# A change to a kernel

A Trainium2 kernel in raw Bass. Each change is traced through the code before it is run; then its result is given, and at the end why.

## The inputs

From the reference program:

~~~python
D_MODEL = 2048
BATCH = 1
SEQ = 256
DEPTH = 2
N_MIXERS = 3
EPS = 1e-6
SB_HEADS = 16
SB_HEAD_DIM = D_MODEL // SB_HEADS
SB_BLOCK = 128
GM_WIDTH = D_MODEL
GM_GROUPS = 16
GM_GROUP_DIM = GM_WIDTH // GM_GROUPS
GM_CHUNK = 128
RET_HEADS = 8
RET_QK_DIM = D_MODEL // RET_HEADS
RET_V_DIM = 2 * D_MODEL // RET_HEADS
RET_CHUNK = 128
ROPE_BASE = 10000.0
D_FF = -(-8 * D_MODEL // (3 * 256)) * 256
kernel_name = "hybrid_sb_gmlp_retention_trunk"
_drawn_inputs = setup_inputs
def setup_inputs(seed: int = 0) -> dict:
    key = jax.random.key(seed)
    ks = jax.random.split(key, 20)
    D, f32 = D_MODEL, jnp.float32
    n_sb = len(range(0, DEPTH, N_MIXERS))
    n_gm = len(range(1, DEPTH, N_MIXERS))
    n_ret = len(range(2, DEPTH, N_MIXERS))
    def w(k, shape, fan_in):
        return jax.random.normal(k, shape, f32) * (fan_in ** -0.5)
    def gain(k, shape):
        return 1.0 + 0.02 * jax.random.normal(k, shape, f32)
    return {
        "x": jax.random.normal(ks[0], (BATCH, SEQ, D), f32),
        "sb_norm": gain(ks[1], (n_sb, D)),
        "sb_w_qkv": w(ks[2], (n_sb, D, 3 * D), D),
        "sb_w_o": w(ks[3], (n_sb, D, D), D),
        "gm_norm": gain(ks[4], (n_gm, D)),
        "gm_w_in": w(ks[5], (n_gm, D, 2 * GM_WIDTH), D),
        "gm_v_norm": gain(ks[6], (n_gm, GM_WIDTH)),
        "gm_w_s": w(ks[7], (n_gm, GM_GROUPS, GM_CHUNK, GM_CHUNK), GM_CHUNK),
        "gm_b_s": 1.0 + 0.1 * jax.random.normal(ks[8], (n_gm, GM_GROUPS, GM_CHUNK), f32),
        "gm_w_o": w(ks[9], (n_gm, GM_WIDTH, D), GM_WIDTH),
        "ret_norm": gain(ks[10], (n_ret, D)),
        "ret_w_qkvg": w(ks[11], (n_ret, D, 6 * D), D),
        "ret_gn": gain(ks[12], (n_ret, 2 * D)),
        "ret_w_o": w(ks[13], (n_ret, 2 * D, D), 2 * D),
        "ffn_norm": gain(ks[14], (DEPTH, D)),
        "ffn_w_gate_up": w(ks[15], (DEPTH, D, 2 * D_FF), D),
        "ffn_w_down": w(ks[16], (DEPTH, D_FF, D), D_FF),
        "final_norm": gain(ks[17], (D,)),
    }
def setup_inputs(seed=0):
    import zlib
    import numpy as np
    out = dict(_drawn_inputs(seed))
    spreads = {}
    factors = {'sb_norm': 3.363,
     'gm_norm': 4.231,
     'gm_v_norm': 24.365,
     'ffn_norm': 3.083,
     'final_norm': 7.972,
     'gm_b_s': 2.741}
    for name, (base, spread) in spreads.items():
        noise = np.random.default_rng([zlib.crc32(name.encode()), seed]).standard_normal(out[name].shape)
        drawn = base * np.exp(spread * noise) if base else spread * noise
        out[name] = __import__('jax').numpy.asarray(drawn.astype(out[name].dtype))
    for name, factor in factors.items():
        out[name] = (out[name] * factor).astype(out[name].dtype)
    return out
~~~

## The kernel

This version passes the check below. Parts that the changes do not touch are left out, as marked.

~~~python
import concourse.bass as bass
from concourse import mybir
from contextlib import ExitStack
def hybrid_trunk(nc, x, sb_norm, sb_w_qkv, sb_w_o, gm_norm, gm_w_in, gm_v_norm, gm_w_s, gm_b_s, gm_w_o,
                 ffn_norm, ffn_w_gate_up, ffn_w_down, final_norm, out):
    f32 = mybir.dt.float32
    f32r = mybir.dt.float32r
    bf16 = mybir.dt.bfloat16
    ALU = mybir.AluOpType
    ACT = mybir.ActivationFunctionType
    AX = mybir.AxisListType
    P = 128
    Q = 32
    S, D = x.shape
    RT = S // P
    F = ffn_w_down.shape[1]
    CH = 512
    KD = D // P
    KF = F // P
    ND = D // CH
    NF = F // CH
    TC = CH // P
    HEADS, DH = 16, D // 16
    HG = TC
    EPS = 1e-6
    SB_SCALE = float(DH) ** -0.5
    RING = 4
    LEAD = 3
    KP = 2
    PD = KD // KP
    PF = KF // KP
    assert PD % RING == 0 and 2 * PF % RING == 0
    AT_QKV = 0
    AT_SBO = AT_QKV + 3 * ND * PD
    AT_UP = [AT_SBO + ND * PD, 0]
    AT_DOWN = [AT_UP[0] + 2 * NF * PD, 0]
    AT_GMI = AT_DOWN[0] + ND * PF
    AT_GMO = AT_GMI + 2 * ND * PD
    AT_UP[1] = AT_GMO + ND * PD
    AT_DOWN[1] = AT_UP[1] + 2 * NF * PD
    PIECES = AT_DOWN[1] + ND * PF
    LATE = PD - TC // KP
    PAIR = [(c, p) for ps in (range(LATE), range(LATE, PD)) for c in range(2) for p in ps]
    SBO_PAIR = [(c, p) for c in range(2) for p in range(LATE)] + [(c, p) for p in range(LATE, PD) for c in range(2)]
    def half(v):
        return v % 2
    ctx = ExitStack()
    with ctx:
        def sb(name, shape, dt=f32):
            return ctx.enter_context(nc.sbuf_tensor(name, shape, dt))
        def sem(name):
            return ctx.enter_context(nc.semaphore(name))
# ... lines 53 to 61 left out
        ident = sb("ident", [P, P])
# ... lines 63 to 79 left out
        HB = KF * S * 4
        def at(name, offset, shape, dt=f32):
            return nc.alloc_sbuf_tensor_at(name, shape, dt, offset=R0 + offset)
        hid_hi = at("hid_hi", 0, [P, KF, S], f32r)
        hid_lo = at("hid_lo", HB, [P, KF, S], f32r)
        rows_first = at("rows_first", 0, [KD, P])
        FREE = KD * S * 4
        CB = RT * CH * 4
        q_s = at("q_s", FREE, [P, RT, CH])
        k_s = at("k_s", FREE + CB, [P, RT, CH])
        v_hi = at("v_hi", FREE + 2 * CB, [P, RT, CH], f32r)
        qT_hi = at("qT_hi", FREE + 3 * CB, [P, HG, S], f32r)
        kT_hi = at("kT_hi", FREE + 4 * CB, [P, HG, S], f32r)
        v_lo = at("v_lo", HB + FREE + 2 * CB, [P, RT, CH], f32r)
        qT_lo = at("qT_lo", HB + FREE + 3 * CB, [P, HG, S], f32r)
        kT_lo = at("kT_lo", HB + FREE + 4 * CB, [P, HG, S], f32r)
        ZW = 3 * P
        ZB = ZW * 4
        keep = at("keep", FREE + 5 * CB, [P, ZW])
        take = at("take", FREE + 5 * CB + ZB, [P, ZW])
        prob = at("prob", FREE + 5 * CB + 2 * ZB, [P, ZW])
        probT_hi = at("probT_hi", FREE + 5 * CB + 3 * ZB, [P, ZW], f32r)
        probT_lo = at("probT_lo", HB + FREE + 5 * CB, [P, ZW], f32r)
        left = at("left", FREE + 5 * CB + 4 * ZB, [P, ZW + 2])
        q_t = at("q_t", HB + FREE, [P, HG, S])
        k_t = at("k_t", HB + FREE + CB, [P, HG, S])
        vn = at("vn", HB + FREE, [P, RT, D])
        wsT = at("wsT", HB + FREE + RT * D * 4, [P, KD, P])
        ws_raw = at("ws_raw", FREE, [P, KD, P])
        u_s = at("u_s", FREE + KD * P * 4, [P, RT, CH])
        ws_cur = at("ws_cur", FREE + KD * P * 4 + CB, [P, TC, P])
        acc = ctx.enter_context(nc.psum_tensor("acc", [P, 2 * RT * CH], f32))
        tp = [ctx.enter_context(nc.psum_tensor(f"tp{i}", [P, TC * S], f32)) for i in range(2)]
        raw_loaded = [sem(f"raw_loaded{i}") for i in range(RING)]
        hi_ready, lo_ready, used = sem("hi_ready"), sem("lo_ready"), sem("used")
        consts_filled, consts_ready = sem("consts_filled"), sem("consts_ready")
        first_loaded, rows_loaded = sem("first_loaded"), sem("rows_loaded")
        rows_turned, cols_ready = sem("rows_turned"), sem("cols_ready")
        x_loaded = [sem(f"x_loaded{c}") for c in range(ND)]
        x0_rest_loaded, w0_half_loaded = sem("x0_rest_loaded"), sem("w0_half_loaded")
        half_hi, half_lo, warm_filled = sem("half_hi"), sem("half_lo"), sem("warm_filled")
        n_turned = [sem(f"n{m}_turned") for m in range(4)]
        n_hi = [sem(f"n{m}_hi") for m in range(4)]
        n_lo = [sem(f"n{m}_lo") for m in range(4)]
        n_sq = [sem(f"n{m}_sq") for m in range(5)]
        n_step, n_total, n_rstd = ({m: sem(f"n{m}_{what}") for m in (0, 1, 2, 3, 5)}
                                   for what in ("step", "total", "rstd"))
        q_out, k_out, v_high, v_out = sem("q_out"), sem("k_out"), sem("v_high"), sem("v_out")
        qk_turned, qkT_high, qkT_ready = sem("qk_turned"), sem("qkT_high"), sem("qkT_ready")
        z_ready, sig_ready = sem("z_ready"), sem("sig_ready")
        scan_ready, prod_ready, prob_ready = sem("scan_ready"), sem("prod_ready"), sem("prob_ready")
        pT_turned, pT_high, pT_ready = sem("pT_turned"), sem("pT_high"), sem("pT_ready")
        o_ready, o_hi, o_lo = sem("o_ready"), sem("o_hi"), sem("o_lo")
        res_ready = [sem(f"res_ready{i}") for i in range(4)]
        gate_ready = [sem(f"gate_ready{i}") for i in range(2)]
        f_res = [sem(f"f_res{i}") for i in range(2)]
        f_turned = [sem(f"f_turned{i}") for i in range(2)]
        f_hi = [sem(f"f_hi{i}") for i in range(2)]
        f_lo = [sem(f"f_lo{i}") for i in range(2)]
        vgain_loaded, fgain_loaded, ws_loaded = sem("vgain_loaded"), sem("fgain_loaded"), sem("ws_loaded")
        ws_turned, wsT_ready, gelu_ready, stats_ready = (sem("ws_turned"), sem("wsT_ready"), sem("gelu_ready"),
                                                         sem("stats_ready"))
        vn_step, vn_ready, ws_cur_ready, mixed_ready = (sem("vn_step"), sem("vn_ready"), sem("ws_cur_ready"),
                                                        sem("mixed_ready"))
        y_ready, y_turned, y_hi, y_lo = sem("y_ready"), sem("y_turned"), sem("y_hi"), sem("y_lo")
        first_rows = sem("first_rows")
        gained, total_r = sem("gained"), [sem("total_r0"), sem("total_r1")]
        step_r, rstd_r = [sem("step_r0"), sem("step_r1")], [sem("rstd_r0"), sem("rstd_r1")]
        out_r0, out_act, out_dve, stored = sem("out_r0"), sem("out_act"), sem("out_dve"), sem("stored")
        block = ctx.enter_context(nc.Block())
        def fills(base, it, per, p):
            return base // RING + it * (per // RING) + p // RING + 1
        def acc_at(chunk, rt):
            return acc[:, bass.ds(half(chunk) * (RT * CH) + rt * CH, CH)]
        def acc_both(chunk):
            return acc[:, bass.ds(half(chunk) * (RT * CH), RT * CH)].rearrange("p (r n) -> p r n", r=RT)
        def tile(t, k):
            return t[:, bass.ds(k, 1), :].rearrange("p k t -> p (k t)")
        @block.sync
        def _(sp):
            def load_x(cs, done):
                sp.dma_start(h[:, :, cs], x[:, cs].rearrange("(r p) n -> p r n", p=P)).then_inc(done, 16)
            def load(base, it, per, p, src, k0):
                if not (base == 0 and isinstance(it, int) and it == 0 and p < RING):
                    sp.wait_ge(lo_ready, base + it * per + p - RING + 1)
                sp.dma_start(raw[:, p % RING], src[:, k0:k0 + KP, :]).then_inc(raw_loaded[p % RING], 16)
            qkv = sb_w_qkv[0].rearrange("(k p) n -> p k n", p=P)
            def qkv_body(j, first):
                for sec in range(3):
                    src = qkv[:, :, bass.ds(j * CH + sec * D, CH)]
                    for p in range(PD):
                        if first and sec == 0 and p == 0:
                            sp.dma_start(raw[:, 0, 0:KP // 2], src[:, 0:KP // 2, :]).then_inc(w0_half_loaded, 16)
                            load_x(slice(0, CH // 2), x_loaded[0])
                            sp.dma_start(raw[:, 0, KP // 2:KP], src[:, KP // 2:KP, :]).then_inc(raw_loaded[0], 16)
                            load_x(slice(CH // 2, CH), x0_rest_loaded)
                            continue
                        if first and sec == 0 and 2 <= p < ND + 1:
                            load_x(slice((p - 1) * CH, p * CH), x_loaded[p - 1])
                        load(AT_QKV, j, 3 * PD, sec * PD + p, src, p * KP)
            def square(base, w, first=0):
                src = w.rearrange("(k p) n -> p k n", p=P)
                with sp.Fori(first, w.shape[1] // CH) as c:
                    for p in range(PD):
                        load(base, c, PD, p, src[:, :, bass.ds(c * CH, CH)], p * KP)
# ... lines 185 to 210 left out
            for sec in range(2):
                with sp.Fori(2 * (1 - sec), ND) as c:
                    for p in range(PD):
                        load(AT_GMI + sec * ND * PD, c, PD, p, w_in[:, :, bass.ds(c * CH + (1 - sec) * D, CH)], p * KP)
            square(AT_GMO, gm_w_o[0])
            ffn(1)
            o = out.rearrange("(r p) n -> p r n", p=P)
            for done, r, cs in ((out_r0, 0, slice(0, D)), (out_dve, 1, slice(0, D // 2)),
                                (out_act, 1, slice(D // 2, D))):
                sp.wait_ge(done, 1)
                sp.dma_start(o[:, r, cs], h[:, r, cs]).then_inc(stored, 16)
            sp.wait_ge(stored, 16 * 3)
        @block.gpsimd
        def _(pool):
            for t, v in ((ident[:, :], 0.0), (below[:, :], 1.0), (upto[:, :], 1.0), (stop[:, :], 1.0),
                         (minus_half[:, :], -0.5), (left[:, ZW:ZW + 2], 1.0)):
                nc.gpsimd.memset(t, v).then_inc(consts_filled, 1)
            pool.wait_ge(consts_filled, 6)
            def select(t, op, fill, base, pattern, mul):
                return nc.gpsimd.affine_select(out=t, in_=t, compare_op=op, fill=fill, base=base, pattern=pattern,
                                               channel_multiplier=mul)
            select(ident[:, :], ALU.not_equal, 1.0, 0, [[-1, P]], 1).then_inc(consts_ready, 1)
            select(below[:, :], ALU.is_gt, 0.0, 0, [[-1, P]], 1).then_inc(consts_ready, 1)
            select(upto[:, :], ALU.is_ge, 0.0, 0, [[1, P]], -1).then_inc(consts_ready, 1)
            select(stop[:, 0:P], ALU.is_ge, 0.0, 0, [[1, P]], -1).then_inc(consts_ready, 1)
            select(stop[:, P:3 * P], ALU.is_ge, 0.0, -P, [[1, 2 * P]], -1).then_inc(consts_ready, 1)
            for m, src in enumerate((ffn_norm[0], gm_norm[0], ffn_norm[1])):
                nc.gpsimd.dma_start(rows[m * KD:(m + 1) * KD, :],
                                    src.rearrange("(k p) -> k p", p=P)).then_inc(rows_loaded, 16)
            nc.gpsimd.dma_start(rows[3 * KD:4 * KD, :], gm_b_s[0]).then_inc(rows_loaded, 16)
            def power(m):
                pool.wait_ge(n_total[m], 1)
                nc.gpsimd.tensor_tensor(out=rstd[:, m, :], in0=total[:, m, :], in1=minus_half[:, :],
                                        op=ALU.pow).then_inc(n_rstd[m], 1)
            power(0)
            nc.gpsimd.dma_start(gain_bc[:, :], gm_v_norm[0:1, :].to_broadcast([P, D])).then_inc(vgain_loaded, 16)
            power(1)
            pool.wait_ge(used, AT_GMI)
            nc.gpsimd.dma_start(ws_raw[:, :, :], gm_w_s[0].rearrange("g t s -> t g s")).then_inc(ws_loaded, 16)
            power(2)
            power(5)
            pool.wait_ge(vn_ready, RT)
            nc.gpsimd.dma_start(gain_bc[:, :], final_norm[0:1, :].to_broadcast([P, D])).then_inc(fgain_loaded, 16)
            power(3)
            for r in range(RT):
                pool.wait_ge(total_r[r], 1)
                nc.gpsimd.tensor_tensor(out=rstd[:, 4, r:r + 1], in0=total[:, 4, r:r + 1],
                                        in1=minus_half[:, r:r + 1], op=ALU.pow).then_inc(rstd_r[r], 1)
        @block.scalar
        def _(act):
            act.dma_start(rows_first[:, :], sb_norm[0].rearrange("(k p) -> k p", p=P)).then_inc(first_loaded, 16)
            def split(base, it, per, p):
                act.wait_ge(raw_loaded[p % RING], 16 * fills(base, it, per, p))
                if not (base == 0 and isinstance(it, int) and it == 0 and p < RING):
                    act.wait_ge(used, base + it * per + p - RING + 1)
                nc.scalar.activation(w_hi[:, p % RING], raw[:, p % RING], ACT.Copy).then_inc(hi_ready, 1)
            def ahead(base, it, per, p):
                if not (base == AT_DOWN[1] and isinstance(it, int) and base + it * per + p + LEAD >= PIECES):
                    split(base, it, per, p + LEAD)
            def turned_gained(m, c, seen):
                act.wait_ge(n_turned[m], seen)
                for k in range(TC):
                    last = nc.scalar.activation(tile(xT_hi, c * TC + k),
                                                tp[0 if m or half(c) == 0 else 1][:, k * S:(k + 1) * S], ACT.Copy,
                                                scale=cols[:, bass.ds(c * TC + (m * KD + k), 1)])
                last.then_inc(n_hi[m], 1)
            def x_tiles_gained(ks, seen):
                act.wait_ge(n_turned[0], seen)
                for k in ks:
                    nc.scalar.activation(tile(xT_hi, k), tp[half(k // TC)][:, (k % TC) * S:(k % TC + 1) * S], ACT.Copy,
                                         scale=cols[:, k:k + 1]).then_inc(n_hi[0], 1)
            def split_half(p, n, done):
                ks = slice(n * KP // 2, (n + 1) * KP // 2)
                nc.scalar.activation(w_hi[:, p, ks], raw[:, p, ks], ACT.Copy).then_inc(done, 1)
            def squares(m, c, src):
                for r in range(RT):
                    last = nc.scalar.activation(junk[:, r], src[:, r], ACT.Square,
                                                accum_out=sumsq[:, m, r, bass.ds(c, 1)])
                last.then_inc(n_sq[m], 1)
            def carry(which, m, c):
                act.wait_ge(res_ready[which], c + 1)
                nc.scalar.activation(h[:, :, bass.ds(c * CH, CH)], res[:, :, :], ACT.Copy)
                squares(m, c, res)
            def norm_chunk(which, m, c):
                carry(which, m, c)
                turned_gained(m, c, c + 1)
            def q_or_k(j, sec, dst, done, t_end):
                act.wait_ge(used, AT_QKV + j * (3 * PD) + t_end)
                if not isinstance(j, int):
                    act.wait_ge(qk_turned, j * 2 - 1 + sec)
                for r in range(RT):
                    last = nc.scalar.activation(dst[:, r], acc_at(j * 3 + sec, r), ACT.Copy, scale=rstd[:, 0, r:r + 1])
                last.then_inc(done, 1)
            def qkT_highs(g, second):
                act.wait_ge(qk_turned, g * 2 + (1 + second))
                dst = kT_hi if second else qT_hi
                nc.scalar.activation(dst[:, :, :], (k_t if second else q_t)[:, :, :], ACT.Copy).then_inc(qkT_high, 1)
            def v_highs(j):
                act.wait_ge(used, AT_QKV + j * (3 * PD) + 3 * PD)
                for r in range(RT):
                    last = nc.scalar.activation(v_hi[:, r], acc_at(j * 3 + 2, r), ACT.Copy, scale=rstd[:, 0, r:r + 1])
                last.then_inc(v_high, 1)
            def sigmoids(g, i):
                act.wait_ge(z_ready, g * HG + (i + 1))
                nc.scalar.activation(keep[:, :], tp[0][:, 0:ZW], ACT.Sigmoid, scale=-SB_SCALE)
                nc.scalar.activation(take[:, :], tp[0][:, 0:ZW], ACT.Sigmoid, scale=SB_SCALE).then_inc(sig_ready, 1)
            def probT_high(g, i):
                act.wait_ge(pT_turned, g * HG + (i + 1))
                nc.scalar.activation(probT_hi[:, :], tp[0][:, CH:CH + ZW], ACT.Copy).then_inc(pT_high, 1)
            def o_high(g, i):
                act.wait_ge(o_ready, g * HG + (i + 1))
                nc.scalar.activation(tile(hid_hi, g * HG + i), tp[1][:, (i % 2) * CH:(i % 2) * CH + S],
                                     ACT.Copy).then_inc(o_hi, 1)
            def attention(g, t):
                if t == 1:
# ... lines 326 to 338 left out
            act.wait_ge(rows_turned, 1)
            nc.scalar.activation(cols[:, 0:KD], tp[1][:, 0:KD], ACT.Copy).then_inc(cols_ready, 1)
            act.wait_ge(cols_ready, 1)
            x_tiles_gained((0, 1), 1)
# ... lines 343 to 351 left out
            def qkv_round(j, with_attention):
                for t in range(3 * PD):
# ... lines 354 to 356 left out
                    if not with_attention:
# ... lines 358 to 362 left out
                        if t == 6:
                            act.wait_ge(rows_turned, 2)
                            nc.scalar.activation(cols[:, KD:5 * KD], tp[0][:, 0:4 * KD],
                                                 ACT.Copy).then_inc(cols_ready, 1)
                    if t == PD - 1:
                        if not with_attention:
# ... lines 369 to 395 left out
            def residual_rest(which, m, base, first):
                with act.Fori(first, ND) as c:
                    for p in range(PD):
                        ahead(base, c, PD, p)
                        if p == 1:
                            carry(which, m, c - 1)
                        if p == 6:
                            turned_gained(m, c - 1, c)
            residual_rest(0, 1, AT_SBO, 2)
            def gate_silu(layer, i, pieces=PD):
                act.wait_ge(used, AT_UP[layer] + pieces + i * (2 * PD))
                for r in range(RT):
                    last = nc.scalar.activation(gate[:, r], acc_at(0, r), ACT.Silu,
                                                scale=rstd[:, 1 + 2 * layer, r:r + 1])
                last.then_inc(gate_ready[layer], 1)
            def hidden_high(layer, i):
                act.wait_ge(f_turned[layer], i + 1)
                nc.scalar.activation(hid_hi[:, bass.ds(i * TC, TC), :],
                                     tp[1][:, :].rearrange("p (k t) -> p k t", k=TC), ACT.Copy).then_inc(f_hi[layer], 1)
            def ffn_up(layer):
                m = 1 + 2 * layer
                for t in range(2 * PD):
# ... lines 418 to 422 left out
                    if t == PD + LATE - 1:
                        act.wait_ge(n_rstd[m], 1)
                        gate_silu(layer, 0, PD + LATE)
                with act.Fori(1, NF) as i:
                    for t in range(2 * PD):
                        ahead(AT_UP[layer], i, 2 * PD, t)
# ... lines 429 to 434 left out
            for it in range(ND // 2):
                for t in range(2 * PF):
                    ahead(AT_DOWN[0], it, 2 * PF, t)
                    if t == PD and it == 0:
                        hidden_high(0, NF - 1)
                    c = 2 * it + t // PF - 1
                    if t % PF == 1 and c >= 0:
                        carry(1, 2, c)
                    if t % PF == 6 and c >= 0:
                        turned_gained(2, c, c + 1)
            def gelu(c, dst, pieces=PD):
                act.wait_ge(used, AT_GMI + pieces + c * PD)
                for r in range(RT):
                    last = nc.scalar.activation(dst[r], acc_at(c, r), ACT.Gelu_apprx_tanh, scale=rstd[:, 2, r:r + 1])
                last.then_inc(gelu_ready, 1)
            def ws_evac(n):
                act.wait_ge(ws_turned, n + 1)
                nc.scalar.activation(wsT[:, n * 8:(n + 1) * 8, :], tp[1][:, :].rearrange("p (g t) -> p g t", g=8),
                                     ACT.Copy).then_inc(wsT_ready, 1)
            for t in range(2 * PD):
                ahead(AT_GMI, 0, 2 * PD, t)
                if t == 1:
                    carry(1, 2, ND - 1)
                if t == 6:
                    turned_gained(2, ND - 1, ND)
                if t == 5:
                    ws_evac(0)
                if t == 7:
                    ws_evac(1)
                if t == PD + LATE - 1:
                    act.wait_ge(n_rstd[2], 1)
                    gelu(0, [vn[:, r, 0:CH] for r in range(RT)], PD + LATE)
                if t == 2 * PD - 1:
                    gelu(1, [vn[:, r, CH:2 * CH] for r in range(RT)])
            with act.Fori(2, ND) as c:
                for p in range(PD):
                    ahead(AT_GMI, c, PD, p)
                    if p == PD - 1:
                        gelu(c, [vn[:, r, bass.ds(c * CH, CH)] for r in range(RT)])
            def y_high(c):
                act.wait_ge(y_turned, c + 1)
                nc.scalar.activation(hid_hi[:, bass.ds(c * TC, TC), :],
                                     tp[0][:, :].rearrange("p (k t) -> p k t", k=TC), ACT.Copy).then_inc(y_hi, 1)
            def u_chunk(c, carried):
                for p in range(PD):
                    ahead(AT_GMI + ND * PD, c, PD, p)
                    if p == 6 and carried:
                        y_high(c - 1)
                    if p == PD - 1:
                        gelu(c + ND, [u_s[:, r] for r in range(RT)])
            u_chunk(0, False)
            with act.Fori(1, ND) as c:
                u_chunk(c, True)
            for p in range(PD):
# ... lines 489 to 493 left out
            def final_squares(c):
                act.wait_ge(res_ready[3], c + 1)
                squares(4, c, h[:, :, c * CH:(c + 1) * CH])
            def last_squares():
                for r in range(RT):
                    act.wait_ge(res_ready[3], ND + r)
                    nc.scalar.activation(junk[:, r], h[:, r, (ND - 1) * CH:ND * CH], ACT.Square,
                                         accum_out=sumsq[:, 4, r, ND - 1:ND]).then_inc(n_sq[4], 1)
# ... lines 502 to 514 left out
            act.wait_ge(gained, ND + 1)
            nc.scalar.activation(h[:, 1, D // 2:], h[:, 1, D // 2:], ACT.Copy, scale=rstd[:, 4, 1:2]).then_inc(out_act, 1)
        @block.vector
        def _(dve):
            def split(base, it, per, p):
                dve.wait_ge(hi_ready, base + it * per + p + 1)
                nc.vector.tensor_tensor(w_lo[:, p % RING], raw[:, p % RING], w_hi[:, p % RING].bitcast(f32),
                                        ALU.subtract).then_inc(lo_ready, 1)
            def ahead(base, it, per, p):
                if not (base == AT_DOWN[1] and isinstance(it, int) and base + it * per + p + LEAD >= PIECES):
                    split(base, it, per, p + LEAD)
            def gained_low(m, c, seen):
                dve.wait_ge(n_hi[m], seen)
                for k in range(TC):
                    last = nc.vector.scalar_tensor_tensor(
                        out=tile(xT_lo, c * TC + k), in0=tp[0 if m or half(c) == 0 else 1][:, k * S:(k + 1) * S],
                        scalar=cols[:, bass.ds(c * TC + (m * KD + k), 1)], in1=tile(xT_hi, c * TC + k).bitcast(f32),
                        op0=ALU.mult, op1=ALU.subtract)
                last.then_inc(n_lo[m], 1)
            def x_tiles_low(ks):
                for k in ks:
                    dve.wait_ge(n_hi[0], k // 2 * 2 + 2)
                    nc.vector.scalar_tensor_tensor(
                        out=tile(xT_lo, k), in0=tp[half(k // TC)][:, (k % TC) * S:(k % TC + 1) * S],
                        scalar=cols[:, k:k + 1], in1=tile(xT_hi, k).bitcast(f32), op0=ALU.mult,
                        op1=ALU.subtract).then_inc(n_lo[0], 1)
            def split_half(p, n, ready, seen, done):
                ks = slice(n * KP // 2, (n + 1) * KP // 2)
                dve.wait_ge(ready, seen)
                nc.vector.tensor_tensor(w_lo[:, p, ks], raw[:, p, ks], w_hi[:, p, ks].bitcast(f32),
                                        ALU.subtract).then_inc(done, 1)
            def turn_res(p, ready, seen, done):
                units = ((0, 1), (2,), (3,), (4,), (5,), (6, 7))[p] if p < 6 else ()
                if p == 0:
                    dve.wait_ge(ready, seen)
                for n in units:
                    for b in (2 * (n % 2), 2 * (n % 2) + 1):
                        a = n // 2
                        last = nc.vector.transpose(
                            tp[0][b * Q:(b + 1) * Q, :].rearrange("p (k r q t) -> p k r q t", k=TC, r=RT, q=4)[:, :, :, a],
                            res[a * Q:(a + 1) * Q, :, :].rearrange("p r (k q c) -> p k r q c", k=TC, q=4)[:, :, :, b])
                if p == 5:
                    last.then_inc(done, 1)
            def mean_square(m, seen):
                dve.wait_ge(n_sq[m], seen)
                nc.vector.tensor_reduce(out=total[:, m, :], in_=sumsq[:, m], op=ALU.add, axis=AX.X).then_inc(n_step[m], 1)
                dve.wait_ge(n_step[m], 1)
                nc.vector.tensor_scalar(total[:, m, :], total[:, m, :], 1.0 / D, EPS, ALU.mult,
                                        ALU.add).then_inc(n_total[m], 1)
            def add_residual(which, chunk, seen, dst):
                dve.wait_ge(used, seen)
                nc.vector.tensor_tensor(dst, acc_both(chunk), h[:, :, bass.ds(chunk * CH, CH)],
                                        ALU.add).then_inc(res_ready[which], 1)
            def v_lows(j):
                dve.wait_ge(v_high, j + 1)
                for r in range(RT):
                    last = nc.vector.scalar_tensor_tensor(out=v_lo[:, r], in0=acc_at(j * 3 + 2, r),
                                                          scalar=rstd[:, 0, r:r + 1], in1=v_hi[:, r].bitcast(f32),
                                                          op0=ALU.mult, op1=ALU.subtract)
                last.then_inc(v_out, 1)
            def qkT_lows(g, second):
                dve.wait_ge(qkT_high, g * 2 + (1 + second))
                dst, high = (kT_lo, kT_hi) if second else (qT_lo, qT_hi)
                nc.vector.tensor_tensor(dst[:, :, :], (k_t if second else q_t)[:, :, :],
                                        high[:, :, :].bitcast(f32), ALU.subtract).then_inc(qkT_ready, 1)
# ... lines 580 to 593 left out
            def probT_lows(g, i):
                dve.wait_ge(pT_high, g * HG + (i + 1))
                nc.vector.tensor_tensor(probT_lo[:, :], tp[0][:, CH:CH + ZW], probT_hi[:, :].bitcast(f32),
                                        ALU.subtract).then_inc(pT_ready, 1)
            def break_stick(g, i):
                n = g * HG + (i + 1)
                dve.wait_ge(sig_ready, n)
                nc.vector.tensor_tensor_scan(left[:, ZW - 1::-1], keep[:, ZW - 1::-1], stop[:, ZW - 1::-1], 1.0,
                                             ALU.mult, ALU.max).then_inc(scan_ready, 1)
                dve.wait_ge(scan_ready, n)
                nc.vector.tensor_tensor(prob[:, :], take[:, :], left[:, 1:ZW + 1], ALU.mult).then_inc(prod_ready, 1)
                dve.wait_ge(prod_ready, n)
                for b in (0, 2):
                    last = nc.vector.tensor_tensor(prob[:, b * P:(b + 1) * P], prob[:, b * P:(b + 1) * P], below[:, :],
                                                   ALU.mult)
                last.then_inc(prob_ready, 1)
            def o_low(g, i):
                dve.wait_ge(o_hi, g * HG + (i + 1))
                nc.vector.tensor_tensor(tile(hid_lo, g * HG + i), tp[1][:, (i % 2) * CH:(i % 2) * CH + S],
                                        tile(hid_hi, g * HG + i).bitcast(f32), ALU.subtract).then_inc(o_lo, 1)
# ... lines 614 to 676 left out
            def residual_rest(which, m, base, first):
                with dve.Fori(first, ND) as c:
                    for p in range(PD):
                        ahead(base, c, PD, p)
                        turn_res(p, res_ready[which], c, n_turned[m])
                        if p == 7:
                            gained_low(m, c - 1, c)
                        if p == PD - 1:
                            dve.wait_ge(n_sq[m], c)
                            add_residual(which, c, base + PD + c * PD, res[:, :, :])
            residual_rest(0, 1, AT_SBO, 2)
            def up_out(layer, i):
                dve.wait_ge(used, AT_UP[layer] + 2 * PD + i * (2 * PD))
                dve.wait_ge(gate_ready[layer], i + 1)
                for r in range(RT):
                    last = nc.vector.scalar_tensor_tensor(
                        out=res[:, r], in0=acc_at(1, r), scalar=rstd[:, 1 + 2 * layer, r:r + 1], in1=gate[:, r],
                        op0=ALU.mult, op1=ALU.mult)
                last.then_inc(f_res[layer], 1)
            def turn_hidden(layer, i, n):
                if n == 0:
                    dve.wait_ge(f_res[layer], i + 1)
                for b in (2 * (n % 2), 2 * (n % 2) + 1):
                    a = n // 2
                    last = nc.vector.transpose(
                        tp[1][b * Q:(b + 1) * Q, :].rearrange("p (k r q t) -> p k r q t", k=TC, r=RT, q=4)[:, :, :, a],
                        res[a * Q:(a + 1) * Q, :, :].rearrange("p r (k q c) -> p k r q c", k=TC, q=4)[:, :, :, b])
                if n == 7:
                    last.then_inc(f_turned[layer], 1)
            def hidden_low(layer, i):
                dve.wait_ge(f_hi[layer], i + 1)
                ks = bass.ds(i * TC, TC)
                nc.vector.tensor_tensor(hid_lo[:, ks, :], tp[1][:, :].rearrange("p (k t) -> p k t", k=TC),
                                        hid_hi[:, ks, :].bitcast(f32), ALU.subtract).then_inc(f_lo[layer], 1)
            def ffn_up(layer):
                m = 1 + 2 * layer
                for t in range(2 * PD):
# ... lines 714 to 719 left out
                    if t == 2 * PD - 1:
                        dve.wait_ge(n_rstd[m], 1)
                        up_out(layer, 0)
                with dve.Fori(1, NF) as i:
                    for t in range(2 * PD):
                        ahead(AT_UP[layer], i, 2 * PD, t)
# ... lines 726 to 745 left out
                        if c:
                            dve.wait_ge(n_sq[2], c)
                        add_residual(1, c, AT_DOWN[0] + (c + 1) * PF, res[:, :, :])
            def v_stats(c):
                dve.wait_ge(gelu_ready, c + 1)
                for r in range(RT):
                    last = nc.vector.bn_stats(tile(stats[:, r], c), vn[:, r, bass.ds(c * CH, CH)])
                last.then_inc(stats_ready, 1)
            for t in range(2 * PD):
                ahead(AT_GMI, 0, 2 * PD, t)
                turn_res(t, res_ready[1], ND, n_turned[2])
                if t == 2:
                    mean_square(2, ND)
                if t == 7:
                    gained_low(2, ND - 1, ND)
                if t == 2 * PD - 2:
                    v_stats(0)
                if t == 2 * PD - 1:
                    v_stats(1)
            with dve.Fori(2, ND) as c:
                for p in range(PD):
                    ahead(AT_GMI, c, PD, p)
                    if p == PD - 1:
                        v_stats(c)
            def norm_v(r):
                dve.wait_ge(n_rstd[5], 1)
                nc.vector.tensor_scalar(vn[:, r], vn[:, r], moments[:, r, 0:1], rstd[:, 5, r:r + 1], ALU.subtract,
                                        ALU.mult).then_inc(vn_step, 1)
                dve.wait_ge(vn_step, r + 1)
                nc.vector.tensor_tensor(vn[:, r], vn[:, r], gain_bc[:, :], ALU.mult).then_inc(vn_ready, 1)
            def ws_mask(c):
                for g in range(TC):
                    last = nc.vector.tensor_tensor(ws_cur[:, g], tile(wsT, c * TC + g), upto[:, :], ALU.mult)
                last.then_inc(ws_cur_ready, 1)
            def gated(c):
                dve.wait_ge(mixed_ready, c + 1)
                dve.wait_ge(gelu_ready, c + (ND + 1))
                for r in range(RT):
                    for g in range(TC):
                        cs = slice(g * P, (g + 1) * P)
                        last = nc.vector.scalar_tensor_tensor(
                            out=res[:, r, cs], in0=tp[1][:, r * CH + g * P:r * CH + (g + 1) * P],
                            scalar=cols[:, bass.ds(c * TC + (4 * KD + g), 1)], in1=u_s[:, r, cs],
                            op0=ALU.add, op1=ALU.mult)
                last.then_inc(y_ready, 1)
            def y_low(c):
                dve.wait_ge(y_hi, c + 1)
                ks = bass.ds(c * TC, TC)
                nc.vector.tensor_tensor(hid_lo[:, ks, :], tp[0][:, :].rearrange("p (k t) -> p k t", k=TC),
                                        hid_hi[:, ks, :].bitcast(f32), ALU.subtract).then_inc(y_lo, 1)
            dve.wait_ge(stats_ready, ND)
            for r in range(RT):
                last = nc.vector.bn_aggr(moments[:, r], stats[:, r].rearrange("p c s -> p (c s)"))
            last.then_inc(n_step[5], 1)
            dve.wait_ge(n_step[5], 1)
            nc.vector.tensor_scalar(total[:, 5, :], moments[:, :, 1], EPS, None, ALU.add).then_inc(n_total[5], 1)
            for p in range(PD):
                ahead(AT_GMI + ND * PD, 0, PD, p)
                if p == 1:
                    dve.wait_ge(wsT_ready, 2)
                    ws_mask(0)
                    dve.wait_ge(vgain_loaded, 16)
                    norm_v(0)
                if p == 3:
                    norm_v(1)
                if p == PD - 1:
                    gated(0)
            with dve.Fori(1, ND) as c:
                for p in range(PD):
                    ahead(AT_GMI + ND * PD, c, PD, p)
                    turn_res(p, y_ready, c, y_turned)
                    if p == 0:
                        ws_mask(c)
                    if p == 7:
                        y_low(c - 1)
# ... lines 821 to 831 left out
            def gain_final(c):
                dve.wait_ge(n_sq[4], c + 1)
                for r in range(RT):
                    last = nc.vector.tensor_tensor(h[:, r, c * CH:(c + 1) * CH], h[:, r, c * CH:(c + 1) * CH],
                                                   gain_bc[:, c * CH:(c + 1) * CH], ALU.mult)
                last.then_inc(gained, 1)
# ... lines 838 to 850 left out
            def last_add(r):
                nc.vector.tensor_tensor(h[:, r, last_cs], acc_at(ND - 1, r), h[:, r, last_cs],
                                        ALU.add).then_inc(res_ready[3], 1)
            def last_mean_square(r):
                dve.wait_ge(n_sq[4], ND + r)
                nc.vector.tensor_reduce(out=total[:, 4, r:r + 1], in_=sumsq[:, 4, r], op=ALU.add,
                                        axis=AX.X).then_inc(step_r[r], 1)
                dve.wait_ge(step_r[r], 1)
                nc.vector.tensor_scalar(total[:, 4, r:r + 1], total[:, 4, r:r + 1], 1.0 / D, EPS, ALU.mult,
                                        ALU.add).then_inc(total_r[r], 1)
                nc.vector.tensor_tensor(h[:, r, last_cs], h[:, r, last_cs], gain_bc[:, last_cs],
                                        ALU.mult).then_inc(gained, 1)
# ... lines 863 to 875 left out
        def _(pe):
            def piece(base, it, per, p, chunk, k0, K, hi, lo, first=False):
                if first and p < 2:
                    pe.wait_ge(half_lo, p + 1)
                else:
                    pe.wait_ge(lo_ready, base + it * per + p + 1)
                for k in range(KP):
                    kt = k0 + k
                    if first:
                        if p == 0 and k == KP // 2:
                            turn_x0(1, x0_rest_loaded)
                        if p < 2 and k == KP // 2:
                            pe.wait_ge(lo_ready, p + 1)
                        pe.wait_ge(n_lo[0], kt + 1)
                    for r in range(RT):
                        rs = slice(r * P, (r + 1) * P)
                        dst = acc_at(chunk, r)
                        nc.tensor.matmul(dst, hi[:, kt, rs], w_hi[:, p % RING, k], start=(kt == 0), stop=False)
                        nc.tensor.matmul(dst, hi[:, kt, rs], w_lo[:, p % RING, k], start=False, stop=False)
                        last = nc.tensor.matmul(dst, lo[:, kt, rs], w_hi[:, p % RING, k], start=False,
                                                stop=(kt == K - 1))
                last.then_inc(used, 1)
            def turn(dst, src):
                for k in range(TC):
                    for r in range(RT):
                        last = nc.tensor.transpose(dst[:, k * S + r * P:k * S + (r + 1) * P],
                                                   src[:, r, k * P:(k + 1) * P], ident[:, :])
                return last
            def turn_rows(dst, src, n):
                nc.tensor.transpose(dst, src[:, :], ident[0:n, 0:n]).then_inc(rows_turned, 1)
            def turn_x(c):
                pe.wait_ge(x_loaded[c], 16)
                if c == 1:
                    pe.wait_ge(cols_ready, 1)
                if c >= 2:
                    pe.wait_ge(n_lo[0], TC * (c - 1))
                turn(tp[c % 2], h[:, :, c * CH:(c + 1) * CH]).then_inc(n_turned[0], 1)
            def turn_x0(u, loaded):
                pe.wait_ge(loaded, 16)
                for k in (2 * u, 2 * u + 1):
                    for r in range(RT):
                        last = nc.tensor.transpose(tp[0][:, k * S + r * P:k * S + (r + 1) * P],
                                                   h[:, r, k * P:(k + 1) * P], ident[:, :])
                last.then_inc(n_turned[0], 1)
            def warm_up(n):
                pe.wait_ge(warm_filled, 1)
                for _ in range(n):
                    nc.tensor.matmul(acc[:, 0:CH], junk[:, 0, 0:P], junk[:, 0, :], start=True, stop=True)
# ... lines 924 to 937 left out
            def turn_prob(g, i):
                pe.wait_ge(prob_ready, g * HG + (i + 1))
                if i:
                    pe.wait_ge(pT_ready, g * HG + i)
                for b in range(3):
                    last = nc.tensor.transpose(tp[0][:, CH + b * P:CH + (b + 1) * P], prob[:, b * P:(b + 1) * P],
                                               ident[:, :])
                last.then_inc(pT_turned, 1)
            def values(g, i):
                pe.wait_ge(pT_ready, g * HG + (i + 1))
                if i >= 2:
                    pe.wait_ge(o_lo, g * HG + (i - 1))
                o = tp[1][:, (i % 2) * CH:(i % 2) * CH + S]
                hs = slice(i * P, (i + 1) * P)
                for n, (dst, cs) in enumerate(((o, slice(0, 2 * P)), (o[:, P:2 * P], slice(2 * P, 3 * P)))):
                    nc.tensor.matmul(dst, v_hi[:, n, hs], probT_hi[:, cs], start=(n == 0), stop=False)
                    nc.tensor.matmul(dst, v_hi[:, n, hs], probT_lo[:, cs], start=False, stop=False)
                    last = nc.tensor.matmul(dst, v_lo[:, n, hs], probT_hi[:, cs], start=False, stop=(n == 1))
                last.then_inc(o_ready, 1)
            def attention(g, t):
                for i in range(HG):
                    if t == 9 + 4 * i:
                        values(g, i)
                    if t == 7 + 4 * i:
                        turn_prob(g, i)
                for i in range(HG):
                    if t == 5 + 4 * i:
                        scores(g, i)
# ... lines 966 to 1009 left out
            def residual_rest(which, base, hi, lo, first):
                with pe.Fori(first, ND) as c:
                    for p in range(PD):
                        piece(base, c, PD, p, c, p * KP, KD, hi, lo)
                    pe.wait_ge(res_ready[which], c)
            residual_rest(0, AT_SBO, hid_hi, hid_lo, 2)
            def ffn_up(layer, which):
                m = 1 + 2 * layer
                for t, (sec, p) in enumerate(PAIR):
                    if sec == 0 and p * KP % TC == 0:
                        pe.wait_ge(n_lo[m], p * KP // TC + 1)
                    if sec == 1 and p == 0:
                        pe.wait_ge(res_ready[which], ND)
                    piece(AT_UP[layer], 0, 2 * PD, t, sec, p * KP, KD, xT_hi, xT_lo)
                with pe.Fori(1, NF) as i:
                    for t in range(2 * PD):
                        if t == 0:
                            pe.wait_ge(gate_ready[layer], i)
                        if t == PD:
                            pe.wait_ge(f_res[layer], i)
                        piece(AT_UP[layer], i, 2 * PD, t, t // PD, (t % PD) * KP, KD, xT_hi, xT_lo)
                pe.wait_ge(gate_ready[layer], NF)
                pe.wait_ge(f_lo[layer], NF - 1)
            ffn_up(0, 0)
            for it in range(ND // 2):
                for t in range(2 * PF):
                    p = t % PF
                    if t == PF - 2 and it == 0:
                        pe.wait_ge(f_lo[0], NF)
                    if t == PF and it == 0:
                        pe.wait_ge(f_res[0], NF)
                    piece(AT_DOWN[0], it, 2 * PF, t, t // PF, p * KP, KF, hid_hi, hid_lo)
                    if t % PF == 1 and t + it > 1:
                        pe.wait_ge(res_ready[1], it * 2 + t // PF)
            for t, (c, p) in enumerate(PAIR):
                if c == 0 and p * KP % TC == 0:
                    pe.wait_ge(n_lo[2], p * KP // TC + 1)
                if c == 1 and p == 0:
                    pe.wait_ge(res_ready[1], ND)
                piece(AT_GMI, 0, 2 * PD, t, c, p * KP, KD, xT_hi, xT_lo)
                if t in (5, 7):
                    n = (t - 5) // 2
                    pe.wait_ge(ws_loaded, 16)
                    if n:
                        pe.wait_ge(wsT_ready, 1)
                    for g in range(8):
                        last = nc.tensor.transpose(tp[1][:, g * P:(g + 1) * P], ws_raw[:, n * 8 + g, :], ident[:, :])
                    last.then_inc(ws_turned, 1)
            with pe.Fori(2, ND) as c:
                pe.wait_ge(gelu_ready, c - 1)
                for p in range(PD):
                    piece(AT_GMI, c, PD, p, c, p * KP, KD, xT_hi, xT_lo)
            def u_chunk(c, first):
                pe.wait_ge(gelu_ready, c + (ND - 1))
                for p in range(PD):
                    piece(AT_GMI + ND * PD, c, PD, p, c, p * KP, KD, xT_hi, xT_lo)
                    if p == 6:
                        pe.wait_ge(ws_cur_ready, c + 1)
                        if first:
                            pe.wait_ge(vn_ready, RT)
                        for r in range(RT):
                            for g in range(TC):
                                last = nc.tensor.matmul(tp[1][:, r * CH + g * P:r * CH + (g + 1) * P], ws_cur[:, g],
                                                        vn[:, r, bass.ds(c * CH + g * P, P)], start=True, stop=True)
                        last.then_inc(mixed_ready, 1)
            u_chunk(0, True)
            with pe.Fori(1, ND) as c:
                u_chunk(c, False)
            pe.wait_ge(gelu_ready, 2 * ND - 1)
            for p in range(PD):
                if p * KP % TC == 0:
                    pe.wait_ge(y_lo, p * KP // TC + 1)
                piece(AT_GMO, 0, PD, p, 0, p * KP, KD, hid_hi, hid_lo)
                if p == 1:
                    pe.wait_ge(y_ready, ND)
                    turn(tp[0], res).then_inc(y_turned, 1)
            pe.wait_ge(gelu_ready, 2 * ND)
            residual_rest(2, AT_GMO, hid_hi, hid_lo, 1)
            ffn_up(1, 2)
# ... lines 1089 to 1116 left out
_INS = ["x", "sb_norm", "sb_w_qkv", "sb_w_o", "gm_norm", "gm_w_in", "gm_v_norm", "gm_w_s", "gm_b_s", "gm_w_o",
        "ffn_norm", "ffn_w_gate_up", "ffn_w_down", "final_norm"]
def kernel(**inputs):
# ... lines 1120 to 1125 left out
    for name in _INS:
# ... lines 1127 to 1132 left out
        args.append(nc.dram_tensor(f"in_{name}", a.shape, _mybir.dt.from_np(a.dtype), kind="ExternalInput").ap())
    rows, width = arrays["in_x"].shape
    out = nc.dram_tensor("out_0", (rows, width), _mybir.dt.float32, kind="ExternalOutput").ap()
# ... lines 1136 to 1139 left out
~~~

## The check

Each version is built for the chip and then run in the instruction-level simulator with its race detector on. The run must end, and the outputs must be finite and agree with the reference within bounds. A version can fail by a data race, a semaphore race, a deadlock, NaN or inf, wrong values, a read of memory that it has not written, or a refusal by the build. The simulator fills memory that was never written with NaN and refuses most reads of bytes that still belong to an earlier tile.

## Change 1, to the kernel above

~~~diff
--- before.py
+++ after.py
@@ -106,6 +106,7 @@
         vn = at("vn", HB + FREE, [P, RT, D])
         wsT = at("wsT", HB + FREE + RT * D * 4, [P, KD, P])
         ws_raw = at("ws_raw", FREE, [P, KD, P])
+        ws_blk = at("ws_blk", FREE + KD * P * 4 + CB + TC * P * 4, [P, KD, P])
         u_s = at("u_s", FREE + KD * P * 4, [P, RT, CH])
         ws_cur = at("ws_cur", FREE + KD * P * 4 + CB, [P, TC, P])
         acc = ctx.enter_context(nc.psum_tensor("acc", [P, 2 * RT * CH], f32))
@@ -137,7 +138,7 @@
         f_hi = [sem(f"f_hi{i}") for i in range(2)]
         f_lo = [sem(f"f_lo{i}") for i in range(2)]
         vgain_loaded, fgain_loaded, ws_loaded = sem("vgain_loaded"), sem("fgain_loaded"), sem("ws_loaded")
-        ws_turned, wsT_ready, gelu_ready, stats_ready = (sem("ws_turned"), sem("wsT_ready"), sem("gelu_ready"),
+        ws_blocks, wsT_ready, gelu_ready, stats_ready = (sem("ws_blocks"), sem("wsT_ready"), sem("gelu_ready"),
                                                          sem("stats_ready"))
         vn_step, vn_ready, ws_cur_ready, mixed_ready = (sem("vn_step"), sem("vn_ready"), sem("ws_cur_ready"),
                                                         sem("mixed_ready"))
@@ -248,6 +249,12 @@
             pool.wait_ge(used, AT_GMI)
             nc.gpsimd.dma_start(ws_raw[:, :, :], gm_w_s[0].rearrange("g t s -> t g s")).then_inc(ws_loaded, 16)
             power(2)
+            pool.wait_ge(ws_blocks, 2)
+            for a in range(4):
+                for b in range(4):
+                    last = nc.gpsimd.tensor_copy(wsT[b * Q:(b + 1) * Q, :, a * Q:(a + 1) * Q],
+                                                 ws_blk[a * Q:(a + 1) * Q, :, b * Q:(b + 1) * Q])
+            last.then_inc(wsT_ready, 1)
             power(5)
             pool.wait_ge(vn_ready, RT)
             nc.gpsimd.dma_start(gain_bc[:, :], final_norm[0:1, :].to_broadcast([P, D])).then_inc(fgain_loaded, 16)
@@ -447,20 +454,12 @@
                 for r in range(RT):
                     last = nc.scalar.activation(dst[r], acc_at(c, r), ACT.Gelu_apprx_tanh, scale=rstd[:, 2, r:r + 1])
                 last.then_inc(gelu_ready, 1)
-            def ws_evac(n):
-                act.wait_ge(ws_turned, n + 1)
-                nc.scalar.activation(wsT[:, n * 8:(n + 1) * 8, :], tp[1][:, :].rearrange("p (g t) -> p g t", g=8),
-                                     ACT.Copy).then_inc(wsT_ready, 1)
             for t in range(2 * PD):
                 ahead(AT_GMI, 0, 2 * PD, t)
                 if t == 1:
                     carry(1, 2, ND - 1)
                 if t == 6:
                     turned_gained(2, ND - 1, ND)
-                if t == 5:
-                    ws_evac(0)
-                if t == 7:
-                    ws_evac(1)
                 if t == PD + LATE - 1:
                     act.wait_ge(n_rstd[2], 1)
                     gelu(0, [vn[:, r, 0:CH] for r in range(RT)], PD + LATE)
@@ -758,6 +757,11 @@
                     mean_square(2, ND)
                 if t == 7:
                     gained_low(2, ND - 1, ND)
+                if t in (9, 11):
+                    dve.wait_ge(ws_loaded, 16)
+                    gs = slice((t - 9) * 4, (t - 7) * 4)
+                    nc.vector.transpose(ws_blk[:, gs, :].rearrange("p g t -> p (g t)"),
+                                        ws_raw[:, gs, :].rearrange("p g t -> p (g t)")).then_inc(ws_blocks, 1)
                 if t == 2 * PD - 2:
                     v_stats(0)
                 if t == 2 * PD - 1:
@@ -802,7 +806,7 @@
             for p in range(PD):
                 ahead(AT_GMI + ND * PD, 0, PD, p)
                 if p == 1:
-                    dve.wait_ge(wsT_ready, 2)
+                    dve.wait_ge(wsT_ready, 1)
                     ws_mask(0)
                     dve.wait_ge(vgain_loaded, 16)
                     norm_v(0)
@@ -1047,14 +1051,6 @@
                 if c == 1 and p == 0:
                     pe.wait_ge(res_ready[1], ND)
                 piece(AT_GMI, 0, 2 * PD, t, c, p * KP, KD, xT_hi, xT_lo)
-                if t in (5, 7):
-                    n = (t - 5) // 2
-                    pe.wait_ge(ws_loaded, 16)
-                    if n:
-                        pe.wait_ge(wsT_ready, 1)
-                    for g in range(8):
-                        last = nc.tensor.transpose(tp[1][:, g * P:(g + 1) * P], ws_raw[:, n * 8 + g, :], ident[:, :])
-                    last.then_inc(ws_turned, 1)
             with pe.Fori(2, ND) as c:
                 pe.wait_ge(gelu_ready, c - 1)
                 for p in range(PD):
~~~

### Trace

1. The hunks, in order.
- `ws_blk`: new SBUF tensor [128, 16, 128] fp32 at `FREE + KD*P*4 + CB + TC*P*4`.
- Semaphore `ws_turned` is renamed `ws_blocks`.
- Pool: waits `ws_blocks >= 2`, makes 16 copies `ws_blk` to `wsT` across quadrants; the last increments `wsT_ready`.
- ACT: `ws_evac` is deleted (wait on `ws_turned`, read of `tp[1]`, write of `wsT`).
- ACT: its calls at t = 5, 7 are deleted.
- DVE: at t = 9, 11 waits `ws_loaded >= 16`, transposes 8 groups `ws_raw` to `ws_blk`, increments `ws_blocks`.
- DVE: the `wsT_ready` wait goes from 2 to 1.
- PE: the transposes into `tp[1]` and their waits on `ws_loaded` and `wsT_ready` are deleted.

2. Constants. S = 256, D = 2048, RT = 2, KD = 16, TC = 4, ND = 4, PD = 8, F = 5632, KF = 44, LATE = 6. HB = 44·256·4 = 45056, FREE = 16384, CB = 4096.

3. Does `ws_blk` overlap something live? `ws_raw` takes 16384..24576, `u_s` 24576..28672, `ws_cur` 28672..30720. `ws_blk` starts at 16384 + 8192 + 4096 + 2048 = 30720 and ends at 38912, below HB. It lies inside `hid_hi`, tiles 30 to 37, so no space is added. `wsT` takes 77824..86016, inside `hid_lo` tiles 32 to 39, unchanged. `y_high` writes only `hid_hi` tiles 0 to 15, below FREE. No gMLP buffer is touched.

4. Is the DVE write of `ws_blk` ordered after the last use of `hid_hi` tiles 30 to 37? The layer-0 down matmuls read them, all before piece AT_GMI. Pool issues the `ws_raw` load after `pool.wait_ge(used, AT_GMI)`, and DVE waits `ws_loaded >= 16` before each transpose. The chain runs PE reads, `used`, DMA, `ws_loaded`, DVE write. The older ACT writes by `hidden_high` precede those matmuls through `f_hi`, `f_lo` and PE's `f_lo[0] >= NF` wait. The same chain covers the attention buffers at those addresses.

5. Shapes and values. t = 9 gives `slice(0, 8)`, t = 11 gives `slice(8, 16)`, so all 16 groups are written under the name `ws_blk` before the count reaches 2. Both operands are contiguous [128, 1024] fp32 in SBUF. The Trainium skill, "VectorE: DVE Perf Modes", states that the DVE transposes each 32×32 block in place. So `ws_blk[a*32+i, g, b*32+j] = ws_raw[a*32+j, g, b*32+i]`. The copy gives `wsT[b*32+i, g, a*32+j] = ws_blk[a*32+i, g, b*32+j] = ws_raw[a*32+j, g, b*32+i]`. With s = b·32+i and t = a·32+j this is `wsT[s, g, t] = ws_raw[t, g, s]`, the full transpose. For a = 1, b = 3, source partitions 32..63, columns 96..127 go to partitions 96..127, columns 32..63. The 16 pairs cover `wsT` once each.

6. Are the Pool copies legal? Both operands are in SBUF, fp32, with 32 partitions starting at 0, 32, 64 or 96, and free shape [16, 32] with group step 128 elements inside the row. For a ≠ b the input and output start in different quadrants. The Trainium skill, "GPSIMD Engine Reference", ties core k to partitions 16k..16k+15 for ordinary compute and also names this engine as the one that moves data across partitions. On whether a plain `tensor_copy` may shift quadrants, the Trainium skill does not say. The question stays open as a risk of refusal by the build.

7. Pool neighbours. Before the copies stands `power(2)`, writing `rstd[:, 2]`; after them `power(5)`, reading `total[:, 5]` and writing `rstd[:, 5]`. Neither touches `ws_blk` or `wsT`. The 16 copies write disjoint blocks and none reads what another writes, so the warning about a core reading another core's fresh output has no case here.

8. Does the increment on the last copy cover the other 15? The same reference says the queue is broadcast, each core takes instructions in order, and an instruction completes only when all eight cores report, idle ones included. A core reaches copy 16 after finishing its share of the earlier ones. `ws_mask(0)` waits `wsT_ready >= 1`, the only increment now, so no other increment can meet it. Later `ws_mask(c)` calls follow on the same DVE queue behind that wait. Whether the detector extends the increment to all 16 copies is a small residual risk.

9. Is there a cycle? `ws_loaded` needs Pool past `power(1)` and `used >= AT_GMI`, which needs only down pieces, split by DVE before this loop. At t = 2 DVE produces `n_total[2]`, releasing `power(2)`. At t = 9 `ws_blocks` becomes 1, at t = 11 it becomes 2. Pool then copies with no further wait. `power(5)` needs `n_total[5]`, issued by DVE before the `wsT_ready` wait. At p == 1 DVE waits for `wsT_ready`, then `n_rstd[5]` in `norm_v(0)`; Pool delivers them in that order. The two `ws_loaded >= 16` waits see one DMA's single increment. Every wait can be met.

10. Waits lost on ACT and PE. ACT loses `ws_turned >= 1, 2`, that is knowledge of PE progress. `turned_gained(2, 3, 4)` waits on `n_turned[2]` and reads `tp[0]`. The first `gelu` waits `used >= AT_GMI + 14`, later than the lost waits, so its write of `vn` over `hid_lo` is still behind the down matmuls. PE loses `ws_loaded` and `wsT_ready >= 1`; it no longer reads `ws_raw`.

11. `tp[1]` after the removal. The next writer is the mixing matmul in `u_chunk(0)`, behind `ws_cur_ready >= 1` and `vn_ready >= 2`, both from DVE. The last earlier readers are `hidden_high(0, NF-1)` and `hidden_low`, and PE waits `f_lo[0] >= NF` in the down loop. Each mixing matmul has `start=True, stop=True`, so it overwrites whatever bits earlier writers left. One user fewer removes a hazard here.

12. Reuse in layer 1. `hidden_high(1, i)` writes tiles 30 to 37 at i = 7, 8, 9, over `ws_blk`, whose last reader is Pool. It waits on `f_turned[1]`, incremented by DVE long after DVE's `wsT_ready >= 1` wait, which orders it behind the copies. `hidden_low(1, ·)` overwrites `wsT` on DVE after the `ws_mask` reads, as before. The call sites in `ffn_up` are left out; the waits inside the functions are printed.

13. DVE neighbours. Before each transpose is the `w_lo` subtraction, after it the next `split`; they touch `raw`, `w_hi`, `w_lo` only. `turn_res` issues nothing for t ≥ 6. The transpose has a single input, so no two-quadrant pairing arises.

14. Weighing. No fault follows from the printed lines: addresses are disjoint, the layout equals the old transpose, counts match and no cycle exists. The open risks rank as a build refusal of the quadrant-shifting Pool copy, then a race report on the first 15 copies. The riskiest new access is the DVE write of `ws_blk` over `hid_hi`, closed by `dve.wait_ge(ws_loaded, 16)` behind `pool.wait_ge(used, AT_GMI)`. The version is expected to pass.

Verdict before the run: it passes the check (chance of passing: 77 in 100).

### Result

The version failed with a data race.

~~~text
RaceCondition: Serialization hazard (Pool instruction with Q7 core 2 writing SBUF partitions 32-47 then Pool instruction with Q7 core 0 writing SBUF partitions 32-47): the earlier instruction is Pool instruction #25 and engine Pool is only synchronized with Pool instructions through #23 when the current instruction issues; two Q7 cores both reading, or both writing, the same 16 SBUF partitions at the same time can corrupt data and hang the Pool engine (seen on trn2 hardware). Make the Pool engine wait for the earlier instruction's completion before it issues the current one.
Earlier instruction:
I-1783 :  PL TensorTensor wait:S[n2_total]>=1 out=[dt.float32@rstd_set+4:[[12, 128], [1, 2]]] in=[dt.float32@total_set+4:[[12, 128], [1, 2]], dt.float32@minus_half_set:[[2, 128], [1, 2]]] op=AluOpType.pow  update:S[n2_rstd]++1
Current instruction:
I-1786 :  PL TensorCopy out=[dt.float32@wsT_69_set+65536:[[2048, 32], [128, 16], [1, 32]]] in=[dt.float32@ws_blk_71_set+32:[[2048, 32], [128, 16], [1, 32]]] 
~~~

## Trying a fix

The message pairs I-1783, Pool instruction #25, with I-1786; Pool is synchronized only through #23. I-1783 is `power(2)`: on 128 partitions its core 2 writes `rstd` on 32-47. I-1786 is the copy for a = 0, b = 1: its output `wsT` starts at partition 32, so core 0 writes 32-47. The wait on `ws_blocks` covers DVE's transposes, not `power(2)`. The added copies without a wait on `n_rstd[2]` set this off. Afterwards `power(5)` makes the same slip in reverse: its cores 2 to 7 touch partitions that cores 0 and 1 used in the copies. Pool has to await `power(2)` before the copies and the last copy before `power(5)`. Among the copies, core 0 always has the lower half of a quadrant and core 1 the upper, so no wait is needed there.

~~~diff
--- before.py
+++ after.py
@@ -250,4 +250,5 @@
             nc.gpsimd.dma_start(ws_raw[:, :, :], gm_w_s[0].rearrange("g t s -> t g s")).then_inc(ws_loaded, 16)
             power(2)
+            pool.wait_ge(n_rstd[2], 1)
             pool.wait_ge(ws_blocks, 2)
             for a in range(4):
@@ -256,4 +257,5 @@
                                                  ws_blk[a * Q:(a + 1) * Q, :, b * Q:(b + 1) * Q])
             last.then_inc(wsT_ready, 1)
+            pool.wait_ge(wsT_ready, 1)
             power(5)
             pool.wait_ge(vn_ready, RT)
~~~

`n_rstd[2]` reaches 1 when `power(2)` completes, and `wsT_ready` reaches 1 at the last copy, so both changes of core mapping stand behind a completion. Each awaited increment is issued earlier on Pool and needs nothing later, so no cycle arises, and no count changes. The main risk left is that the detector does not extend the last copy's increment to the other 15, or that a hidden race on `ws_blk` or `wsT` appears. Passing is likely. Chance of passing: 85 in 100.

The patched version passed the check.

The run confirms that the two added waits suffice, and that one increment on the last copy serves all 16 for the detector; the patched version was not run on a chip. It does not show that the second wait is needed, since no run had the first alone; that one rests on the core mapping. Both Pool copies and block transposes stay. The patch gives up any overlap of the copies with `power(2)` and `power(5)`.

## Why change 1 failed

The deciding rule comes from the message: two Q7 cores may not both write, or both read, the same 16 partitions unsynchronized, whatever the bytes. The Trainium skill, "GPSIMD Engine Reference", says that consecutive Pool instructions do not hold the cores together. Before the change `power(2)` was followed by `power(5)`, with operands that also start at partition 0, so each core kept its own partitions.

The trace in hindsight. Step 7 went wrong: "Neither touches `ws_blk` or `wsT`. The 16 copies write disjoint blocks and none reads what another writes". These facts hold, but the step took disjoint bytes to suffice on Pool and never asked which core writes which partitions.

Step 6 held the needed fact, "32 partitions starting at 0, 32, 64 or 96", but used it only to ask whether the copies are legal; the build accepted the copy. Its tie of core k to partitions 16k..16k+15 does not hold for the operands of these copies that start at partition 32, 64 or 96, since the cores are counted from the operand's start partition. Listing the cores of `wsT[b * Q:(b + 1) * Q, ...]` beside those of `power(2)` and `power(5)`, and finding no Pool wait for a Pool completion on either side of the copies, would have shown unordered pairs.

Step 14's "No fault follows from the printed lines" is therefore false. Step 4 names the wrong wait, though its conclusion holds: the down matmuls first read tiles 30 to 37 at p = 15 to 18, before the `f_lo[0] >= NF` wait at t = PF - 2 = 20, and it is `pe.wait_ge(f_lo[layer], NF - 1)` at the end of `ffn_up` that orders them behind `hidden_high` at i = 7 to 9. Step 8's residual risk did not come true: the patched version keeps the single increment on the last copy and passed.

To carry over. When a change adds a Pool instruction with an operand that starts on another partition than those of its Pool neighbours, list per Q7 core the 16-partition groups it reads and those it writes, and check that it issues only after the completion of every earlier Pool instruction in which another core reads a group that it reads, or writes a group that it writes, even in a different tensor. A read of bytes that another core wrote needs the same order. Then do the same for the Pool instructions that follow.
